# A change to a kernel

A Trainium2 kernel in raw Bass. Each change is traced through the code before it is run; then its result is given, and at the end why.

## The inputs

From the reference program:

~~~python
D_MODEL = 1024
BATCH = 1
SEQ = 1024
DEPTH = 2
DEC_BATCH = 1
DEC_SEQ = 32
PAST_LEN = 128
CHUNK = 64
N_META = 16
MIX_W = D_MODEL
ATTN_W = MIX_W // 2
LRU_W = MIX_W - ATTN_W
V_DIM = 64
N_HEADS = ATTN_W // V_DIM
QK_NOPE = 64
QK_ROPE = 32
Q_LORA = 768
KV_LORA = 256
LRU_BLOCKS = 8
LRU_BW = LRU_W // LRU_BLOCKS
LRU_C = 8.0
CONV_W = 4
D_FF = 4 * D_MODEL
ROPE_THETA = 10000.0
Q_BLOCK = 128
EPS = 1e-6
SM_SCALE = (QK_NOPE + QK_ROPE) ** -0.5
IN_SPLITS = (Q_LORA, Q_LORA + KV_LORA, Q_LORA + KV_LORA + QK_ROPE, Q_LORA + KV_LORA + QK_ROPE + LRU_W)
IN_W = Q_LORA + KV_LORA + QK_ROPE + 2 * LRU_W
kernel_name = "hybrid_streaming_mla_rglru_step"
_drawn_inputs = setup_inputs
def setup_inputs(seed: int = 0) -> dict:
    key = jax.random.key(seed)
    ks = jax.random.split(key, 27)
    f32 = jnp.float32
    def nrm(k, shape, scale):
        return jax.random.normal(k, shape, f32) * scale
    def gain(k, shape):
        return 1.0 + 0.02 * jax.random.normal(k, shape, f32)
    u = jax.random.uniform(ks[19], (DEPTH, LRU_W), f32, 0.9, 0.999)
    return {
        "x_prompt": nrm(ks[0], (BATCH, SEQ, D_MODEL), 1.0),
        "x_sample": nrm(ks[1], (DEC_BATCH, DEC_SEQ, D_MODEL), 1.0),
        "cache_ckv": nrm(ks[2], (DEPTH, DEC_BATCH, PAST_LEN, KV_LORA), 1.0),
        "cache_kpe": nrm(ks[3], (DEPTH, DEC_BATCH, PAST_LEN, QK_ROPE), 1.0),
        "state_lru_h": nrm(ks[4], (DEPTH, DEC_BATCH, LRU_W), 0.5),
        "state_conv": nrm(ks[5], (DEPTH, DEC_BATCH, CONV_W - 1, LRU_W), 1.0),
        "meta_tokens": nrm(ks[6], (N_META, D_MODEL), 1.0),
        "norm_mix_g": gain(ks[7], (DEPTH, D_MODEL)),
        "w_in": nrm(ks[8], (DEPTH, D_MODEL, IN_W), D_MODEL ** -0.5),
        "q_norm_g": gain(ks[9], (DEPTH, Q_LORA)),
        "w_uq": nrm(ks[10], (DEPTH, Q_LORA, N_HEADS * (QK_NOPE + QK_ROPE)), Q_LORA ** -0.5),
        "kv_norm_g": gain(ks[11], (DEPTH, KV_LORA)),
        "w_ukv": nrm(ks[12], (DEPTH, KV_LORA, N_HEADS * (QK_NOPE + V_DIM)), KV_LORA ** -0.5),
        "conv_w": nrm(ks[13], (DEPTH, CONV_W, LRU_W), CONV_W ** -0.5),
        "conv_b": nrm(ks[14], (DEPTH, LRU_W), 0.02),
        "w_gate_a": nrm(ks[15], (DEPTH, LRU_BLOCKS, LRU_BW, LRU_BW), LRU_BW ** -0.5),
        "b_gate_a": nrm(ks[16], (DEPTH, LRU_W), 0.02),
        "w_gate_x": nrm(ks[17], (DEPTH, LRU_BLOCKS, LRU_BW, LRU_BW), LRU_BW ** -0.5),
        "b_gate_x": nrm(ks[18], (DEPTH, LRU_W), 0.02),
        "lru_lambda": jnp.log(u) - jnp.log1p(-u),
        "attn_out_g": gain(ks[20], (DEPTH, ATTN_W)),
        "lru_out_g": gain(ks[21], (DEPTH, LRU_W)),
        "w_out": nrm(ks[22], (DEPTH, MIX_W, D_MODEL), MIX_W ** -0.5),
        "norm_mlp_g": gain(ks[23], (DEPTH, D_MODEL)),
        "w_up": nrm(ks[24], (DEPTH, D_MODEL, D_FF), D_MODEL ** -0.5),
        "w_down": nrm(ks[25], (DEPTH, D_FF, D_MODEL), D_FF ** -0.5),
        "final_norm_g": gain(ks[26], (D_MODEL,)),
    }
def setup_inputs(seed=0):
    import zlib
    import numpy as np
    out = dict(_drawn_inputs(seed))
    spreads = {}
    factors = {'q_norm_g': 4.24,
     'b_gate_a': 8.0,
     'b_gate_x': 5.473,
     'attn_out_g': 11.875,
     'lru_out_g': 11.527,
     'norm_mlp_g': 2.893,
     'final_norm_g': 7.96}
    for name, (base, spread) in spreads.items():
        noise = np.random.default_rng([zlib.crc32(name.encode()), seed]).standard_normal(out[name].shape)
        drawn = base * np.exp(spread * noise) if base else spread * noise
        out[name] = __import__('jax').numpy.asarray(drawn.astype(out[name].dtype))
    for name, factor in factors.items():
        out[name] = (out[name] * factor).astype(out[name].dtype)
    return out
~~~

## The kernel

This version passes the check below. Parts that the changes do not touch are left out, as marked.

~~~python
from contextlib import ExitStack
import numpy as np
import concourse.bass as bass
from concourse import mybir
F32 = mybir.dt.float32
F32R = mybir.dt.float32r
ALU = mybir.AluOpType
ACT = mybir.ActivationFunctionType
AX_X = mybir.AxisListType.X
P = 128
DM, SEQ, DEPTH, DEC, PAST = 1024, 1024, 2, 32, 128
NMETA, QL, KVL, ROPE, NOPE, NH, LRU, ATT, CW, DFF = 16, 768, 256, 32, 64, 8, 512, 512, 4, 4096
VD = 64
EPS = 1e-6
SM_SCALE = float((NOPE + ROPE) ** -0.5)
STREAM = NMETA + SEQ
TOK = STREAM + DEC
T = TOK + 2
CH = T // 3
KW = 1296
KCH = KW // 3
PAST_A, META2, OWN2 = TOK, TOK + PAST, TOK + PAST + NMETA
PAST_B, KEY_END = OWN2 + DEC, OWN2 + DEC + NMETA
# ... lines 24 to 32 left out
GROUPS, GT = 4, 8
NB = B_MLP + GROUPS * 2 * GT
U_XR, U_GR, U_GATE, U_CKV = [0, 1, 2, 3], [4, 5, 8, 9], [6, 10, 14, 18], [12, 13]
U_KR, U_CQ = 16, [17, 20, 21, 22, 23, 24]
U_UQ, U_K, U_V = [25, 26, 27, 28, 29, 30], 31, 35
U_OY, U_OO, U_MLP = [45 + _c for _c in range(8)], 53, 61
NU = U_MLP + GROUPS * 2 * GT
SUM_MIX, SUM_KV, SUM_Y, SUM_Q, SUM_O, SUM_MLP = 1, 2, 3, 4, 5, 6
# ... lines 41 to 45 left out
READ = {U_KR: ("kr_ev", 1)}
for _c in range(4):
    READ[U_XR[_c]] = ("xr_ev", _c + 1)
    READ[U_GR[_c]] = ("gr_ev", _c + 1)
    READ[U_GATE[_c]] = ("gate_r", _c + 1)
# ... lines 51 to 53 left out
for _c in range(2):
    READ[U_CKV[_c]] = ("ckv_ev", _c + 1)
    READ[U_UQ[_c]] = ("qr_raw", _c + 1)
for _c in range(6):
# ... lines 58 to 64 stand in the diff
for _c in range(4):
    LAST_UNIT[B_XR[_c]] = U_XR[_c]
    LAST_UNIT[B_GR[_c]] = U_GR[_c]
    LAST_UNIT[B_GATE[_c]] = U_GATE[_c] + 1
    LAST_UNIT[B_OO + _c] = U_OO + 2 * _c + 1
for _c in range(2):
    LAST_UNIT[B_CKV[_c]] = U_CKV[_c]
for _c in range(6):
# ... lines 73 to 77 left out
for _c, _m in enumerate(OY_TILES):
    LAST_UNIT[B_OY + _c] = U_OY[OY_ORDER.index(_m[-1])]
for _c in range(2 * GT * GROUPS):
    LAST_UNIT[B_MLP + _c] = U_MLP + _c
WCOLS = {b: 1024 for b in range(NB)}
for _c in range(4):
    WCOLS[B_GATE[_c]] = 256
for _c in range(6):
    WCOLS[B_UQ + _c] = 768
WCOLS[B_OY + 3] = WCOLS[B_OY + 4] = 512
V_GMIX, V_QG, V_KVG, V_CW, V_CB, V_BA, V_BX, V_LAM, V_AG, V_LG, V_MG, V_GNEXT = 0, 8, 14, 16, 32, 36, 40, 44, 48, 52, 56, 64
# ... lines 89 to 98 left out
PAIRS = ([block_pair(t, 0) for t in (0, 1, 2)] + [block_pair(t, 1) for t in (3, 0, 4, 1, 5, 2)]
         + [block_pair(6, 2), SAMPLE_PAIR] + [block_pair(t, 2) for t in (0, 7, 1, 2)] + [LAST_PAIR] + [block_pair(t, 2) for t in (3, 4, 5)])
NP = len(PAIRS)
LAG = 3
OUT_LAG = LAG + 1
MX_AT = list(range(2, 13))
# ... lines 105 to 111 stand in the diff
    return max(b for b in range(3) if Q_BANKS[b][0] <= q0)
# ... lines 113 to 161 left out
def trunk(nc, xT, wst, vec, fgain, ropeC, ropeS, ident_in, past_ckv, past_kpe, h0, conv0,
          yT, ckv_out, kpe_out, h_out, conv_out, x_scr, sum_scr):
    ctx = ExitStack()
    with ctx:
        enter = ctx.enter_context
        TB, KB = T * 4, KW * 4
        total = 6 * 4096 + 8 * TB + 16 * TB + 8 * TB + 256 + 4 * TB + 2 * KB + KB + 2 * TB + TB
        base = -(-nc.sbuf_base // 32) * 32
        enter(nc.sbuf_tensor("arena", [P, (total + 64) // 4], F32))
# ... lines 171 to 176 left out
        def place(name, region, offset, cols, dt=F32):
            return nc.alloc_sbuf_tensor_at(name, [P, cols], dt, offset=regions[region] + offset, align_bytes=8)
# ... lines 179 to 188 left out
        t1, t2, t3 = (tp[i][:, 0:T] for i in range(3))
# ... lines 190 to 193 left out
        kpe = place("kpe", "KP", 0, KW)
# ... lines 195 to 198 left out
        rs = place("rs", "RS", 0, T)
        cqh = [place(f"cqh{i}", *(("F", 2 * i * TB) if i < 2 else ("R", i * TB)), T, F32R) for i in range(6)]
        cql = [place(f"cql{i}", *(("F", (2 * i + 1) * TB) if i < 2 else ("R", (8 + i) * TB)), T, F32R) for i in range(6)]
        ckvh = [place("ckvh0", "R", 6 * TB, KW, F32R), place("ckvh1", "R", 14 * TB, KW, F32R)]
        ckvl = [place(f"ckvl{i}", "CK", i * KB, KW, F32R) for i in range(2)]
        qn, qr = tiles("qn", "X", 0, 4), tiles("qr", "X", 4, 2)
        rtmp = place("rtmp", "X", 6 * TB, T)
        kf = [place(f"kf{i}", "R", 8 * TB + i * KB, KW) for i in range(4)]
# ... lines 207 to 210 left out
        ks = [[place("keh", "R", 2 * TB, KW, F32R), place("kel", "R", 2 * TB + KB, KW, F32R)],
              [place("koh", "CK", 0, KW, F32R), place("kol", "CK", KB, KW, F32R)]]
        pd = [place(f"pd{i}", "X", 4 * TB + 1536 * i, 384) for i in range(P_RING)]
        pn = [place(f"pn{i}", "X", 4 * TB + 1536 * (P_RING + i), 384) for i in range(P_RING)]
        pl = place("pl", "X", 4 * TB + 1536 * 2 * P_RING, 64 + DEC)
        ps_ = place("psmp", "X", 4 * TB + 1536 * 2 * P_RING + 4 * (64 + DEC), DEC)
        def p_tile(g):
# ... lines 218 to 224 stand in the diff
        yl = tiles("yl", "R", 12, 4, F32R)
        oh, ol = tiles("oh", "X", 4, 4, F32R), tiles("ol", "X", 0, 4, F32R)
        osq = place("osq", "CK", 0, T)
        osqt = place("osqt", "CK", TB, T)
        msq = place("msq", "CS", TB, T)
        xmh, xml = tiles("xmh", "R", 8, 8, F32R), tiles("xml", "R", 0, 8, F32R)
        fh, fl = tiles("fh", "X", 0, 8, F32R), tiles("fl", "G", 0, 8, F32R)
        def sb(name, shape, dt=F32):
            return enter(nc.sbuf_tensor(name, shape, dt))
# ... lines 234 to 236 left out
        sp2, spw = sb("sp2", [P, 4]), sb("spw", [P, 16])
# ... lines 238 to 248 left out
        comp = nc.alloc_sbuf_tensor_at("comp", [16, 2 * TOK // 16], F32, offset=regions["KP"] + TB, align_bytes=8)
        ps = enter(nc.psum_tensor("ps", [P, 8, 512], F32))
# ... lines 251 to 255 left out
        S = {}
        for name, per in (
            ("dve_chain", DVE_CHAIN), ("raw0", 16 * NB // 2), ("raw1", 16 * NB // 2), ("w_hi", NB), ("w_lo", NB), ("mm", NU),
            ("sum", 6), ("vec_in", 16), ("small_in", 48), ("table_in", 32), ("const_in", 0), ("const_set", 0),
            *((f"x_in{m}", 16) for m in range(8)), *((f"x_load{m}", 0) for m in range(8)), ("x_out", 16 * 8), ("xg_hi", 8), ("xg_lo", 8), ("sq", 8), ("sq_sum", 7),
            ("root", 6), ("rstd", 6),
            ("xr_ev", 4), ("xr_raw", 0), ("conv", 4), ("xc_hi", 4), ("xc_lo", 4),
# ... lines 263 to 278 stand in the diff
            sem(name, per)
        block = enter(nc.Block())
        def col(c):
            return vecs[:, c:c + 1]
# ... lines 283 to 287 left out
        def sum_rest(s):
            return ps[:, 3 * s + 2, CH:CH + T - SUM_END]
        def half(e):
            return slice(64 * e, 64 * e + 64)
# ... lines 292 to 297 stand in the diff
        @block.sync
        def _(sp):
            for m in range(8):
                sp.dma_start(x[m], xT[m]).then_inc(S[f"x_load{m}"], 16)
# ... lines 302 to 306 left out
            for L in range(DEPTH):
                def w(name, k):
                    assert k > 0, name
                    sp.wait_ge(S[name], L * PER[name] + k)
                def load(b):
                    w("w_lo", b)
                    sp.dma_start(raw[b % 2][:, :], wst[L * NB + b]).then_inc(S[f"raw{b % 2}"], 16)
                if L:
# ... lines 315 to 320 stand in the diff
                sp.dma_start(h0s[:, :], h0[L]).then_inc(S["small_in"], 16)
                sp.dma_start(xs[:, :, 0:CW - 1], conv0[L]).then_inc(S["small_in"], 16)
                sp.dma_start(past[:, :, :], past_ckv[L]).then_inc(S["small_in"], 16)
# ... lines 324 to 330 stand in the diff
                def turned(h):
                    src = qr[h // 4][32 * (h % 4):32 * (h % 4) + 32, :]
                    sp.dma_start(ra[h // 2][PE_ROWS[h % 2], :], src).then_inc(S[f"ra{h // 4}"], 16)
# ... lines 334 to 346 left out
                for h in range(NH + 1):
# ... lines 348 to 364 left out
                    if h >= 1:
                        k = h - 1
                        w("s_ev", 3 * (k + 1))
                        sp.dma_start(sum_scr[k:k + 1, :], srow[64 * (k % 2):64 * (k % 2) + 1, 0:TOK]).then_inc(S["sum_out"], 16)
# ... lines 369 to 382 stand in the diff
                        sp.dma_start(raw[n][:, :], wst[L * NB + 2 * i + n]).then_inc(S[f"raw{n}"], 16)
            for m in range(8):
                sp.wait_ge(S["yout"], m + 1)
                sp.dma_start(yT[m], x[m]).then_inc(S["y_st"], 16)
            sp.wait_ge(S["y_st"], 16 * 8)
        @block.tensor
        def _(pe):
            PASSES = (("h", "h"), ("h", "l"), ("l", "h"))
            for L in range(DEPTH):
                def w(name, k):
                    assert k > 0, name
                    pe.wait_ge(S[name], L * PER[name] + k)
# ... lines 395 to 406 left out
                def product(dst, u, b, woff, rhs_h, rhs_l, ready=None):
# ... lines 408 to 410 left out
                    for k in range(n):
                        if ready:
                            ready(k)
                        for i, (a, c) in enumerate(PASSES):
                            wt = (whi if a == "h" else wlo)[b % 2][:, woff + 128 * k:woff + 128 * k + 128]
                            r = (rhs_h if c == "h" else rhs_l)[k]
                            for q in range(3):
                                mm = nc.tensor.matmul(dst(q), wt, r(q), start=(k == 0 and i == 0), stop=(k == n - 1 and i == 2))
                    mm.then_inc(S["mm"], 1)
                def tok(tile):
                    return lambda q: tile[:, q * CH:(q + 1) * CH]
# ... lines 422 to 433 stand in the diff
                    sum_of(SUM_MIX, msq)
# ... lines 435 to 440 left out
                if L == 0:
                    for k in range(8):
                        x_ready(k)
                        for c in (0, 1):
                            if k == 0:
                                w("w_lo", B_XR[c] + 2)
                            dst = to_slot(U_XR[c])
# ... lines 448 to 490 left out
                def max_step(h, s):
                    e = h % 2
                    rows = slice(0, MAX_ROWS[e])
                    if s >= 2:
                        w("mxred", h * NMX + s - 1)
# ... lines 496 to 505 stand in the diff
                            w("mxt", h)
                            w("mt_lo", h)
                    for q0, k0, n, c0 in MAXES[s][0]:
                        mm = nc.tensor.matmul(ps[:, max_bank(h, s), c0:c0 + n], qs[e][0][rows, q0:q0 + P], ks[e][0][rows, k0:k0 + n],
# ... lines 510 to 515 left out
                for j in range(4):
                    product(lambda q: ps[:, 3 * slot_of(U_K + j) + q, 0:KCH], U_K + j, B_UK, 256 * j,
                            [(lambda q, t=t: t[:, q * KCH:(q + 1) * KCH]) for t in ckvh],
                            [(lambda q, t=t: t[:, q * KCH:(q + 1) * KCH]) for t in ckvl])
                    if j >= 1:
                        max_step(0, 2 * j - 2)
                        max_step(0, 2 * j - 1)
# ... lines 523 to 535 stand in the diff
                    if t + 6 < NMX:
# ... lines 537 to 549 stand in the diff
                        w("p", gk + 1)
# ... lines 551 to 555 left out
                        mm = nc.tensor.matmul(ps[0:65, bank, c0:c0 + n], v[:, v0:v0 + 65], p_tile(gk)[:, 0:n],
                                              start=(k in FIRST), stop=(k in LAST))
                        mm.then_inc(S["pv"], 1)
                    if h < NH:
                        rows = slice(0, ALL_ROWS[e])
# ... lines 561 to 595 left out
                def mlp_group(gg, first):
                    for k in range(2 * GT):
                        u, b = U_MLP + k, B_MLP + k
                        pe.wait_ge(S["w_lo"], L * NB + gg * (2 * GT) + (b + 2))
                        if k < 2:
                            pe.wait_ge(S["res_add"], L * PER["res_add"] + gg * 8 + (7 + k))
                        else:
                            name, j = ("relu", k - 1) if k < GT + 2 else ("res_add", 8 + k - 2 - GT + 1)
                            pe.wait_ge(S[name], L * PER[name] + gg * 8 + j)
                        rh, rl = (MH, ML) if k < GT else (FH, FL)
                        for kk in range(8):
                            if first and k == 0:
                                w("xm_lo", kk + 1)
                            if k == GT:
                                pe.wait_ge(S["f_lo"], L * PER["f_lo"] + gg * GT + (kk + 1))
                            for i, (a, c) in enumerate(PASSES):
                                wt = (whi if a == "h" else wlo)[b % 2][:, 128 * kk:128 * kk + 128]
                                for q in range(3):
                                    mm = nc.tensor.matmul(ps[:, 3 * slot_of(u) + q, 0:CH], wt, (rh if c == "h" else rl)[kk](q),
                                                          start=(kk == 0 and i == 0), stop=(kk == 7 and i == 2))
                        mm.then_inc(S["mm"], 1)
# ... lines 617 to 625 stand in the diff
                mm = nc.tensor.matmul(ps[:, q, 0:CH], ones[:, :], msq[:, q * CH:(q + 1) * CH], start=True, stop=True)
            mm.then_inc(S["mm"], 1)
        @block.scalar
        def _(act):
# ... lines 630 to 641 left out
            for L in range(DEPTH):
                def w(name, k):
                    assert k > 0, name
                    act.wait_ge(S[name], L * PER[name] + k)
                def split(b):
                    w(f"raw{b % 2}", 16 * (b // 2 + 1))
                    w("mm", LAST_UNIT[b - 2] + 1)
                    n = WCOLS[b]
                    nc.scalar.activation(whi[b % 2][:, 0:n], raw[b % 2][:, 0:n], ACT.Copy).then_inc(S["w_hi"], 1)
# ... lines 651 to 677 left out
                def gelu_b(c):
                    w("g_cube", c + 1)
                    nc.scalar.activation(t2[:, :], t2[:, :], ACT.Tanh, scale=GELU_C).then_inc(S["g_tanh"], 1)
                w("vec_in", 16)
                w("spw_abs", 1)
                nc.scalar.activation(spw[:, 4:8], spw[:, 0:4], ACT.Exp, scale=-1.0).then_inc(S["spw_exp"], 1)
                split(2)
# ... lines 685 to 692 stand in the diff
                split(5)
# ... lines 694 to 785 left out
                def kslot_hi(e):
                    nc.scalar.activation(ks[e][0][KEY_ROWS[e], :], kpe[KEY_ROWS[e], :], ACT.Copy).then_inc(S["kslot_hi"], 1)
                def qn_hi(h):
                    w("qn", h // 2 + 1)
                    if h >= 2:
                        w("s", (h - 1) * NP)
                    rows = half(h % 2)
                    nc.scalar.activation(qs[h % 2][0][rows, :], qn[h // 2][rows, :], ACT.Copy).then_inc(S["qn_hi"], 1)
# ... lines 794 to 811 left out
                def o_out(h, n):
                    w("pv", h * NP + BANK_LAST[n] + 1)
                    d, r = o[h // 2], half(h % 2)
                    q0, q1 = Q_BANKS[n]
                    nc.scalar.activation(d[r, q0:q1], ps[0:64, O_BANKS[n], 0:q1 - q0], ACT.Copy).then_inc(S["o_ev"], 1)
                w("v_one", 1)
# ... lines 818 to 830 stand in the diff
                    dst = p_tile(gi)
                    w("s", gi + 1)
                    if P_BEFORE[gi] is not None:
                        w("pv", P_BEFORE[gi] + 1)
                    src = ps[:, gi % 3, :]
                    for r0, r1, c0, c1 in p_parts(i):
                        ins = nc.scalar.activation(dst[r0:r1, c0:c1], src[r0:r1, c0:c1], ACT.Exp, scale=SM_SCALE)
                    ins.then_inc(S["p"], 1)
                    for n_bank in range(3):
                        hb, ib = divmod(gi - OUT_LAG - BANK_LAST[n_bank], NP)
                        if ib == 0 and hb >= 0:
# ... lines 842 to 847 stand in the diff
                        c = Y_AT.index(i)
                        if c == 0:
                            w("y_n", 4)
                            w("q_lo", NH)
                        nc.scalar.activation(yh[c][:, :], g[c][:, :], ACT.Copy, scale=col(V_LG + c)).then_inc(S["y_hi"], 1)
# ... lines 853 to 873 stand in the diff
                        split(35 + m // 2)
                    w("res_add", m + 1)
# ... lines 876 to 882 stand in the diff
                        if not (last and L == DEPTH - 1 and k >= 2 * GT - 2):
                            b = B_MLP + k + 2
                            act.wait_ge(S["mm"], L * NU + gg * (2 * GT) + (U_MLP + k + 1))
                            act.wait_ge(S[f"raw{b % 2}"], L * PER["raw0"] + gg * (16 * GT) + 16 * (b // 2 + 1))
                            nc.scalar.activation(whi[b % 2][:, :], raw[b % 2][:, :], ACT.Copy).then_inc(S["w_hi"], 1)
                        if first and k == 0:
                            w("xm_sum", 7)
                            root(SUM_MLP, rs, DM)
                        if k < GT:
                            act.wait_ge(S["relu"], L * PER["relu"] + gg * GT + (k + 1))
                            nc.scalar.activation(msq[:, :], msq[:, :], ACT.Square).then_inc(S["f_sq"], 1)
                            act.wait_ge(S["f_sq"], L * PER["f_sq"] + gg * GT + (k + 1))
                            nc.scalar.activation(fh[k][:, :], msq[:, :], ACT.Copy).then_inc(S["f_hi"], 1)
                        elif last:
                            m = k - GT
                            w("res_add", GROUPS * 8 + m + 1)
                            if L < DEPTH - 1:
                                nc.scalar.activation(xgh[m][:, :], x[m], ACT.Copy, scale=col(V_GNEXT + m)).then_inc(S["xg_hi"], 1)
                            if m >= 2:
                                act.wait_ge(S["sq_sum"], L * 7 + 7 + (m - 1))
                            nc.scalar.activation((rs if m else msq)[:, :], x[m], ACT.Square).then_inc(S["sq"], 1)
# ... lines 904 to 911 left out
        def _(dve):
# ... lines 913 to 929 left out
            for L in range(DEPTH):
                chain = [0]
                def w(name, k):
                    assert k > 0, name
                    dve.wait_ge(S[name], L * PER[name] + k)
                def link(ins):
                    chain[0] += 1
                    ins.then_inc(S["dve_chain"], 1)
                    w("dve_chain", chain[0])
                def split(b):
                    w("w_hi", b + 1)
                    n = WCOLS[b]
                    V.tensor_tensor(wlo[b % 2][:, 0:n], raw[b % 2][:, 0:n], whi[b % 2][:, 0:n].bitcast(F32), ALU.subtract).then_inc(S["w_lo"], 1)
                def rstd(dst, n):
                    w("root", n)
                    V.reciprocal(dst[:, :], dst[:, :]).then_inc(S["rstd"], 1)
                    w("rstd", n)
                def scaled(u, dst, by, name):
                    w("mm", u + 1)
                    V.tensor_tensor(chunks(dst), slot(u), chunks(by), ALU.mult).then_inc(S[name], 1)
                def lo(dst, src, hi, name, gain=None):
                    if gain is None:
                        V.tensor_tensor(dst, src, hi.bitcast(F32), ALU.subtract).then_inc(S[name], 1)
                    else:
                        V.scalar_tensor_tensor(out=dst, in0=src, scalar=gain, in1=hi.bitcast(F32), op0=ALU.mult, op1=ALU.subtract)\
                            .then_inc(S[name], 1)
# ... lines 956 to 1012 left out
                V.scalar_tensor_tensor(out=spw[:, 0:4], in0=sp2[:, :], scalar=2.0, in1=lam, op0=ALU.mult, op1=ALU.add).then_inc(S["spw_abs"], 1)
# ... lines 1014 to 1024 left out
                V.scalar_tensor_tensor(out=sp2[:, :], in0=p_, scalar=4.0, in1=sp2[:, :], op0=ALU.mult, op1=ALU.add).then_inc(S["sp2"], 1)
                if L:
                    dve.wait_ge(S["x_out"], L * 128)
                dve.wait_ge(S["sq"], L * 8 + 8)
                dve.wait_ge(S["xg_lo"], L * 8 + 8)
# ... lines 1030 to 1039 stand in the diff
                conv(1)
                xr_out(3)
                split(5)
                conv(2)
                conv(3)
# ... lines 1045 to 1052 stand in the diff
                lru_b(0)
                split(9)
                scaled(U_GR[2], g[2], rs, "gr_ev")
                scaled(U_GR[3], g[3], rs, "gr_ev")
# ... lines 1057 to 1086 left out
                V.tensor_copy(hbuf[:, 3, 1:2], xc[3][:, TOK - 1:TOK]).then_inc(S["hid_out"], 1)
# ... lines 1088 to 1096 left out
                for c in range(2):
                    V.tensor_copy(ckv[c][:, PAST_A:META2], past[:, c, :])
                    V.tensor_copy(ckv[c][:, META2:OWN2], ckv[c][:, 0:NMETA])
                    V.tensor_copy(ckv[c][:, OWN2:PAST_B], ckv[c][:, STREAM:TOK])
                    V.tensor_copy(ckv[c][:, PAST_B:KEY_END], past[:, c, 0:NMETA])
                    ins = V.memset(ckv[c][:, KEY_END:KW], 0.0)
                ins.then_inc(S["ckv_full"], 1)
# ... lines 1104 to 1113 stand in the diff
                cq_low(0)
                cq_low(1)
# ... lines 1116 to 1133 stand in the diff
                rstd(rs, SUM_Q)
# ... lines 1135 to 1148 left out
                scaled(U_UQ[4], qn[2], rs, "qn")
                split(27)
                scaled(U_UQ[5], qn[3], rs, "qn")
# ... lines 1152 to 1174 stand in the diff
                    w("mxmm", h * NMX + s + 1)
                    for lo_, hi_, c0, n, tile, part in MAXES[s][1]:
                        ins = V.reduce_max(mxp[lo_:hi_, tile, part:part + 1], ps[lo_:hi_, max_bank(h, s), c0:c0 + n], AX_X)
                    ins.then_inc(S["mxred"], 1)
# ... lines 1179 to 1197 left out
                def divide(j):
                    w("inv_in", 32 * (j + 1))
                    w("o_ev", 3 * (2 * j + 2))
                    V.memset(o[j][:, TOK:T], 0.0)
                    V.tensor_tensor(o[j][:, 0:TOK], o[j][:, 0:TOK], rc[:, 0:TOK], ALU.mult).then_inc(S["o"], 1)
# ... lines 1203 to 1223 stand in the diff
                                sums_out(hb, n_bank)
                        if h + 1 < NH:
# ... lines 1226 to 1240 left out
                def add_up(u, m, name):
                    w("mm", u + 1)
                    xm3 = x[m].rearrange("p (c n) -> p c n", c=3)
                    V.tensor_tensor(xm3, xm3, slot(u), ALU.add).then_inc(S[name], 1)
                def add_y(i):
                    w(f"x_in{OY_ORDER[i]}", 16)
# ... lines 1247 to 1256 stand in the diff
                add_y(4)
# ... lines 1258 to 1278 stand in the diff
                def mlp_group(gg, first, last):
# ... lines 1280 to 1299 left out
                            V.tensor_tensor(xm3, xm3, slot(u), ALU.add).then_inc(S["res_add"], 1)
# ... lines 1301 to 1317 left out
        def _(pool):
# ... lines 1319 to 1321 left out
            for L in range(DEPTH):
                def w(name, k):
                    assert k > 0, name
                    pool.wait_ge(S[name], L * PER[name] + k)
                def sum_squares(acc, tmp, n, sq, out):
                    for m in range(1, n):
                        w(sq, m + 1)
                        if m > 1:
                            w(out, m - 1)
                        G.tensor_tensor(acc, acc, tmp, ALU.add).then_inc(S[out], 1)
                def cube(c):
                    w("g_sq", c + 1)
                    G.tensor_scalar(t2[:, :], t2[:, :], 0.044715, 1.0, ALU.mult, ALU.add).then_inc(S["g_poly"], 1)
# ... lines 1335 to 1351 left out
                y_add(2)
# ... lines 1353 to 1359 stand in the diff
                    pool.dma_start(kpe[r, PAST_B:KEY_END], past_kpe[L, :, 0:NMETA]).then_inc(S["kpe"], 16)
                pool.dma_start(kpe_out[L], kpe[0:ROPE, 0:TOK]).then_inc(S["kpe_out"], 16)
                w("ckv_full", 1)
# ... lines 1363 to 1366 left out
                pool.dma_start(h_out[L], hbuf[:, :, :]).then_inc(S["small_out"], 16)
                pool.dma_start(conv_out[L], cbuf[:, :, :, :]).then_inc(S["small_out"], 16)
                cq_add(5)
# ... lines 1370 to 1375 stand in the diff
                w("ra0", 64)
# ... lines 1377 to 1391 left out
                def few_shifts(h):
                    e = h % 2
                    w("mt_lo", h + 1)
                    q = q_both[e][SHIFT_ROW[e]:SHIFT_ROW[e] + 1, :].bitcast(F32).rearrange("a (h n) -> a h n", h=2)
# ... lines 1396 to 1407 stand in the diff
                        save_x(m)
# ... lines 1409 to 1416 left out
_OUTS = [("yT", (8, P, T)), ("ckv_out", (DEPTH, 2, P, TOK)), ("kpe_out", (DEPTH, ROPE, TOK)), ("h_out", (DEPTH, P, 4, 2)),
# ... lines 1418 to 1481 left out
    inv = (f32(10000.0) ** (-np.arange(0, ROPE, 2, dtype=f32) / f32(ROPE))).astype(f32)
# ... lines 1483 to 1497 left out
    yT, ckv, kpe, hs, cv = (res[f"out_{n}"] for n, _ in _OUTS)
    y = yT.reshape(DM, T).T
    ckv = ckv.reshape(DEPTH, KVL, TOK).transpose(0, 2, 1)
    kpe = kpe.transpose(0, 2, 1)
# ... lines 1502 to 1506 left out
~~~

## The check

Each version is built for the chip and then run in the instruction-level simulator with its race detector on. The run must end, and the outputs must be finite and agree with the reference within bounds. A version can fail by a data race, a semaphore race, a deadlock, NaN or inf, wrong values, a read of memory that it has not written, or a refusal by the build. The simulator fills memory that was never written with NaN and refuses most reads of bytes that still belong to an earlier tile. The race detector takes semaphore waits and drains, with what follows from them, as order. Queue order serves between TensorE's matmuls and transposes, except in the row-tile case below; on another engine it does not order a compute instruction's write after an earlier compute instruction's read, whatever the distance. It also counts as data races, when nothing orders them, two engines on one PSUM bank and 32-partition quadrant, reads included; two matmuls from different row tiles of one tiling mode into one bank and quadrant; and two Pool instructions in which different Q7 cores both read or both write the same 16 partitions, the cores being counted from each operand's start partition. A wait on an engine's compute instruction covers its earlier compute instructions. Most reads of SBUF or PSUM bytes last written under another tensor's name are refused, padding included.

## Change 1, to the kernel above

~~~diff
--- before.py
+++ after.py
@@ -58,7 +58,7 @@
     READ[U_CQ[_c]] = ("cq_ev", _c + 1)
 for _c in range(8):
     READ[U_OY[_c]] = ("oy_ev", _c + 1)
-    READ[U_OO + _c] = ("res_add", _c + 1)
+    READ[U_OO + _c] = ("oo_ev", _c + 1)
 for _c in range(10):
     READ[U_V + _c] = ("v_ev", _c + 1)
 LAST_UNIT = {}
@@ -105,7 +105,7 @@
 MX_END = MX_AT[-1] + 1
 INVERT_AT = 10
 Y_AT = [3, 6, 9, 14]
-DVE_CHAIN = 87
+DVE_CHAIN = 86
 VTILES = [P * t for t in range(10)]
 VW = 65 * NH
 def group(q0):
@@ -218,7 +218,7 @@
             kind = p_kind(g)
             buf = pd[BUF[g]] if kind == "diag" else pn[BUF[g]] if kind == "whole" else pl if kind == "last" else ps_
             return buf[:, p_offset(g % NP):]
-        rc = place("rc", "X", 4 * TB + 1536 * 8, T)
+        rc = place("rc", "R", 6 * TB, T)
         srow = place("srow", "KP", 0, T)
         o = tiles("o", "X", 0, 4)
         yh = tiles("yh", "R", 8, 4, F32R)
@@ -263,16 +263,16 @@
             ("gate_r", 4), ("gate_t", 4), ("gate_i", 4), ("root_t", 4), ("lru_w", 4), ("hid", 4),
             ("gr_ev", 4), ("g_sq", 4), ("g_cube", 4), ("g_tanh", 4), ("y", 4),
             ("ckv_ev", 2), ("ckv_sq", 2), ("ckv_sum", 1), ("ckv_n", 2), ("ckv_hi", 2), ("ckv_lo", 2),
-            ("kr_ev", 1), ("kpe_new", 1), ("kpe", 16 * 4), ("kpe_ones", 1), ("kpe_out", 16), ("kv_out", 32), ("ckv_full", 1), ("hid_out", 1), ("small_out", 32), ("g_poly", 4), ("spw_abs", 1), ("spw_exp", 1), ("sp2", 1),
+            ("kr_ev", 1), ("kpe_new", 1), ("kpe", 16 * 4), ("kpe_copy", 1), ("kpe_ones", 1), ("kpe_out", 16), ("kv_out", 32), ("ckv_full", 1), ("hid_out", 1), ("small_out", 32), ("g_poly", 4), ("spw_abs", 1), ("spw_exp", 1), ("sp2", 1),
             ("cq_ev", 6), ("cq_sq", 6), ("cq_sum", 5), ("cq_hi", 6), ("cq_lo", 6),
             ("qr_raw", 2), ("qn", 4), ("qr_ev", 2), ("qr", 2), ("ra0", 16 * 4), ("ra1", 16 * 4),
             ("y_sq", 4), ("y_sum", 3), ("y_n", 4), ("v_one", 1), ("v_ev", 10), ("kf", 4),
             ("kslot_hi", 2), ("kslot_lo", 2),
-            ("slot1_set", 2), ("p_zero", 5), ("qn_hi", NH), ("q_hi", NH), ("q_lo", NH), ("s", NH * NP), ("p", NH * NP),
+            ("slot1_set", 2), ("p_zero", 5), ("qn_hi", NH), ("q_hi", NH), ("k_hi", NH), ("q_lo", NH), ("s", NH * NP), ("p", NH * NP),
             ("pv", NH * NP), ("mxmm", NH * NMX), ("mxred", NH * NMX), ("mxc", NH), ("mxt", NH), ("mt_hi", NH), ("mt_lo", NH),
             ("aug", 32 * NH), ("aug_few", 32 * NH), ("o_ev", 3 * NH), ("s_ev", 3 * NH), ("sum_out", 16 * NH), ("sum_in", 16 * 4), ("inv", 4), ("inv_out", 16 * 4),
-            ("inv_in", 16 * NH), ("o", 4), ("o_sq", 4), ("o_sum", 3), ("o_n", 4), ("o_hi", 4), ("o_lo", 4),
-            ("y_hi", 4), ("y_lo", 4), ("oy_ev", 8), ("xm_hi", 8), ("xm_lo", 8), ("xm_sq", 8), ("xm_sum", 7),
+            ("inv_in", 16 * NH), ("o", 4), ("o_sq", 4), ("o_sum", 3), ("o_hi", 4), ("o_lo", 4),
+            ("y_hi", 4), ("y_lo", 4), ("oy_ev", 8), ("oo_ev", 8), ("xm_hi", 8), ("xm_lo", 8), ("xm_sq", 8), ("xm_sum", 7),
             ("relu", GROUPS * GT), ("f_sq", GROUPS * GT), ("f_hi", GROUPS * GT), ("f_lo", GROUPS * GT), ("res_add", 8 + GROUPS * 8),
             ("yout", 8), ("y_st", 0),
         ):
@@ -292,6 +292,8 @@
         PE_ROWS, KEY_ROWS = [slice(64, 96), slice(0, 32)], [slice(64, 97), slice(0, 64)]
         SHIFT_ROW = [96, 32]
         MAX_ROWS, ALL_ROWS = [96, P], [97, P]
+        def flat_sums(j):
+            return sum_scr[2 * j:2 * j + 2, :].rearrange("a (r n) -> (a r) n", r=8)
         def slot_parts(h):
             j, e = h // 2, h % 2
             return (qs[e], qn[j], half(e)), (qs[e], ra[j], PE_ROWS[e]), (ks[e], kf[j], half(e))
@@ -315,6 +317,9 @@
                     for n in (0, 1):
                         sp.wait_ge(S["w_lo"], L * NB + n)
                         sp.dma_start(raw[n][:, :], wst[L * NB + n]).then_inc(S[f"raw{n}"], 16)
+                load(2)
+                load(3)
+                if L:
                     sp.wait_ge(S["xg_hi"], L * 8 + 8)
                     sp.wait_ge(S["xg_lo"], L * 8 + 8)
                     sp.dma_start(vecs[:, :], vec[L]).then_inc(S["vec_in"], 16)
@@ -324,7 +329,7 @@
                 w("sum", SUM_MIX)
                 sp.dma_start(cosT[:, :], ropeC).then_inc(S["table_in"], 16)
                 sp.dma_start(sinT[:, :], ropeS).then_inc(S["table_in"], 16)
-                with sp.Fori(1, 14) as i:
+                with sp.Fori(2, 14) as i:
                     for n in (0, 1):
                         sp.wait_ge(S["w_lo"], L * NB + 2 * i + n)
                         sp.dma_start(raw[n][:, :], wst[L * NB + 2 * i + n]).then_inc(S[f"raw{n}"], 16)
@@ -369,14 +374,9 @@
                         if k % 2 == 1:
                             j = k // 2
                             w("sum_out", 16 * (k + 1))
-                            flat = sum_scr[2 * j:2 * j + 2, :].rearrange("a (r n) -> (a r) n", r=8)
-                            sp.dma_start(comp[:, :], flat).then_inc(S["sum_in"], 16)
-                            w("inv", j + 1)
-                            sp.dma_start(flat, comp[:, :]).then_inc(S["inv_out"], 16)
-                            w("inv_out", 16 * (j + 1))
-                            for e in range(2):
-                                sp.dma_start(rc[half(e), 0:TOK], sum_scr[2 * j + e:2 * j + e + 1, :].to_broadcast([64, TOK]))\
-                                    .then_inc(S["inv_in"], 16)
+                            if j:
+                                w("inv_out", 16 * j)
+                            sp.dma_start(comp[:, :], flat_sums(j)).then_inc(S["sum_in"], 16)
                 with sp.Fori(16, NB // 2) as i:
                     for n in (0, 1):
                         sp.wait_ge(S["w_lo"], L * NB + 2 * i + n)
@@ -422,12 +422,13 @@
                 def to_slot(u):
                     return lambda q: ps[:, 3 * slot_of(u) + q, 0:CH]
                 def sum_of(n, tile):
-                    if n > 1 or L:
+                    if n == 1 and L == 0:
+                        pe.wait_ge(S["const_in"], 48)
+                    else:
                         pe.wait_ge(S["root"], L * PER["root"] + n - 1)
                     for q in range(2):
                         nc.tensor.matmul(ps[:, 6 + q, :], ones[:, :], tile[:, 512 * q:512 * q + 512], start=True, stop=True)
                     nc.tensor.matmul(sum_rest(slot_of(sum_at(n, L))), ones[:, :], tile[:, SUM_END:T], start=True, stop=True).then_inc(S["sum"], 1)
-                pe.wait_ge(S["const_in"], 48)
                 XH, XL = [tok(t) for t in xgh], [tok(t) for t in xgl]
                 def mix_sum():
                     pe.wait_ge(S["sq_sum"], L * 7 + 7)
@@ -496,10 +497,12 @@
                     if s == 0:
                         w("qn_hi", h + 1)
                         w("q_hi", h + 1)
+                        w("k_hi", h + 1)
                         if h == 0:
                             w("kslot_hi", 1)
                             w("root", SUM_Q)
                         if h == 1:
+                            w("v_ev", 10)
                             w("kslot_hi", 2)
                             w("slot1_set", 2)
                         if h >= 1:
@@ -523,13 +526,13 @@
                 w("w_lo", B_UV + 2)
                 for t in range(10):
                     if t < 3:
-                        w("kf", 4)
+                        w("kf", 3)
                     else:
                         w("v_ev", t - 2)
                     c0 = VTILES[t]
                     for k in range(2):
                         for i, (a, c) in enumerate((("h", "h"), ("h", "l"), ("l", "h"))):
-                            mm = nc.tensor.matmul(ps[:, t % 3, :], (ckvh if a == "h" else ckvl)[k][:, c0:c0 + P],
+                            mm = nc.tensor.matmul(ps[:, 3 + t % 3, :], (ckvh if a == "h" else ckvl)[k][:, c0:c0 + P],
                                                   (whi if c == "h" else wlo)[B_UV % 2][:, 512 * k:512 * k + 512],
                                                   start=(k == 0 and i == 0), stop=(k == 1 and i == 2))
                     mm.then_inc(S["mm"], 1)
@@ -537,13 +540,15 @@
                         max_step(0, t + 6)
                     if t == 6:
                         max_rows(0)
-                w("v_ev", 10)
+                w("kf", 4)
                 w("kslot_lo", 1)
                 for gi in range(NH * NP + LAG):
                     h, i = divmod(gi, NP)
                     e = h % 2
                     if gi >= LAG:
                         gk = gi - LAG
+                        if gk == 0:
+                            w("v_ev", 10)
                         hk, k = divmod(gk, NP)
                         kt, _, q0, n, _ = PAIRS[k]
                         bank, c0 = o_place(q0)
@@ -617,9 +622,8 @@
                         if first and k == 0:
                             w("xm_sum", 7)
                             sum_of(SUM_MLP, msq)
-                mlp_group(0, True)
-                with pe.Fori(1, GROUPS) as gg:
-                    mlp_group(gg, False)
+                for gg in range(GROUPS):
+                    mlp_group(gg, gg == 0)
             pe.wait_ge(S["sq_sum"], DEPTH * 7 + 7)
             pe.wait_ge(S["res_add"], DEPTH * PER["res_add"])
             for q in range(3):
@@ -685,8 +689,10 @@
                 if L == 0:
                     w("xg_lo", 8)
                     nc.scalar.activation(chunks(xr[0][:, CW - 1:CW - 1 + T]), slot(U_XR[0]), ACT.Copy).then_inc(S["xr_raw"], 1)
+                    split(3)
                 root(SUM_MIX, rs, DM)
-                split(3)
+                if L:
+                    split(3)
                 split(4)
                 xc_hi(0)
                 w("sp2", 1)
@@ -818,13 +824,14 @@
                 for t in range(10):
                     w("mm", U_V + t + 1)
                     dst = v[:, VW * t:VW * (t + 1)].rearrange("p (h d) -> p h d", h=NH)[:, :, 0:64]
-                    nc.scalar.activation(dst, ps[:, t % 3, :].rearrange("p (h d) -> p h d", h=NH), ACT.Copy).then_inc(S["v_ev"], 1)
+                    nc.scalar.activation(dst, ps[:, 3 + t % 3, :].rearrange("p (h d) -> p h d", h=NH), ACT.Copy).then_inc(S["v_ev"], 1)
+                    if t == 2:
+                        w("qr", 2)
+                        qn_hi(1)
+                    if t == 4:
+                        nc.scalar.activation(spw[:, 4:8], spw[:, 0:4], ACT.Exp, scale=-1.0)
                     if t == 6:
                         shift_hi(0)
-                kslot_hi(1)
-                w("qr", 2)
-                qn_hi(1)
-                split(30)
                 w("p_zero", 5)
                 for gi in range(NH * NP):
                     h, i = divmod(gi, NP)
@@ -842,6 +849,8 @@
                             o_out(hb, n_bank)
                     if i == MX_END + 1 and h + 1 < NH:
                         shift_hi(h + 1)
+                    if h == 0 and i == MX_END + 2:
+                        split(30)
                     if i == NP - 1 and 2 <= h + 2 < NH:
                         qn_hi(h + 2)
                     if h == NH - 1 and i in Y_AT:
@@ -853,21 +862,24 @@
                 o_out(NH - 1, 2)
                 for m in range(5):
                     act.dma_start(x[m], (x_scr if L else xT)[m]).then_inc(S[f"x_in{m}"], 16)
-                for j in range(4):
-                    if j == 3:
-                        split(31)
+                def o_high(j):
                     w("o", j + 1)
+                    nc.scalar.activation(oh[j][:, :], o[j][:, :], ACT.Copy, scale=col(V_AG + j)).then_inc(S["o_hi"], 1)
+                def o_square(j):
                     if j >= 2:
                         w("o_sum", j - 1)
                     nc.scalar.activation((osqt if j else osq)[:, :], o[j][:, :], ACT.Square).then_inc(S["o_sq"], 1)
+                w("pv", NH * NP)
+                for j in range(3):
+                    o_high(j)
+                    o_square(j)
+                split(31)
+                o_high(3)
+                o_square(3)
                 split(32)
                 root(SUM_O, rs, ATT)
                 split(33)
-                for j in range(4):
-                    w("o_n", j + 1)
-                    nc.scalar.activation(oh[j][:, :], o[j][:, :], ACT.Copy, scale=col(V_AG + j)).then_inc(S["o_hi"], 1)
-                    if j == 0:
-                        split(34)
+                split(34)
                 split(35)
                 for m in range(8):
                     if m and m % 2 == 0:
@@ -876,7 +888,7 @@
                     nc.scalar.activation(xmh[m][:, :], x[m], ACT.Copy, scale=col(V_MG + m)).then_inc(S["xm_hi"], 1)
                     if m >= 2:
                         w("xm_sum", m - 1)
-                    nc.scalar.activation((rs if m else msq)[:, :], x[m], ACT.Square).then_inc(S["xm_sq"], 1)
+                    nc.scalar.activation((osq if m else msq)[:, :], x[m], ACT.Square).then_inc(S["xm_sq"], 1)
                 split(B_MLP + 1)
                 def mlp_group(gg, first, last):
                     for k in range(2 * GT):
@@ -1030,10 +1042,13 @@
                 for c in range(4):
                     link(V.memset(xr[c][:, 0:CW - 1], 0.0))
                 split(2)
-                rstd(rs, 1)
+                if L == 0:
+                    split(3)
+                rstd(rs, SUM_MIX)
                 xr_out(0)
                 xr_out(1)
-                split(3)
+                if L:
+                    split(3)
                 conv(0)
                 xr_out(2)
                 split(4)
@@ -1045,8 +1060,8 @@
                 xc_lo(0)
                 split(6)
                 scaled(U_GR[0], g[0], rs, "gr_ev")
+                scaled(U_GR[1], g[1], rs, "gr_ev")
                 split(7)
-                scaled(U_GR[1], g[1], rs, "gr_ev")
                 split(8)
                 lru_a(0)
                 xc_lo(1)
@@ -1104,10 +1119,7 @@
                 w("kpe_new", 1)
                 V.memset(kpe[:, KEY_END:KW], 0.0)
                 V.tensor_copy(kpe[:, META2:OWN2], kpe[:, 0:NMETA])
-                link(V.tensor_copy(kpe[:, OWN2:PAST_B], kpe[:, STREAM:TOK]))
-                link(V.memset(kpe[32:64, PAST_A:KW], 0.0))
-                V.memset(kpe[32:33, :], 1.0)
-                V.memset(kpe[96:97, :], 1.0).then_inc(S["kpe_ones"], 1)
+                V.tensor_copy(kpe[:, OWN2:PAST_B], kpe[:, STREAM:TOK]).then_inc(S["kpe_copy"], 1)
                 def cq_low(c):
                     w("cq_hi", c + 1)
                     lo(cql[c][:, :], cq[c][:, :], cqh[c][:, :], "cq_lo", col(V_QG + c))
@@ -1116,18 +1128,22 @@
                 w("root", SUM_Y)
                 scaled(U_CQ[4], cq[4], rs, "cq_ev")
                 split(21)
-                rstd(t3, SUM_Y)
                 cq_low(2)
                 cq_low(3)
                 scaled(U_CQ[5], cq[5], rs, "cq_ev")
                 cq_low(4)
                 cq_low(5)
                 split(22)
+                w("kpe_copy", 1)
+                link(V.memset(kpe[32:64, PAST_A:KW], 0.0))
+                V.memset(kpe[32:33, :], 1.0)
+                V.memset(kpe[96:97, :], 1.0).then_inc(S["kpe_ones"], 1)
                 w("kv_out", 32)
                 for c in range(2):
                     w("ckv_hi", c + 1)
                     lo(ckvl[c][:, :], ckv[c][:, :], ckvh[c][:, :], "ckv_lo")
                 split(23)
+                rstd(t3, SUM_Y)
                 for c in range(4):
                     V.tensor_tensor(g[c][:, :], g[c][:, :], t3[:, :], ALU.mult).then_inc(S["y_n"], 1)
                 split(24)
@@ -1152,23 +1168,30 @@
                 w("mm", U_UQ[5] + 1)
                 V.memset(v[:, :].rearrange("p (t d) -> p t d", d=65)[:, :, 64:65], 1.0).then_inc(S["v_one"], 1)
                 split(28)
-                def load_hi(h):
+                def load_q(h):
                     if h == 0:
                         w("ra0", 64)
-                        w("kf", 1)
-                    if h == 1:
-                        w("mm", U_V + 10)
-                    if h == 2:
-                        w("kf", 4)
                     if h == 4:
                         w("ra1", 64)
                     if h >= 2:
                         w("s", (h - 1) * NP)
                     if h % 2 == 1 and h >= 3:
                         V.memset(qs[1][0][32:33, :].bitcast(F32), 0.0)
-                    for dst, src, rows in slot_parts(h)[1:]:
-                        ins = V.tensor_copy(dst[0][rows, :], src[rows, :])
-                    ins.then_inc(S["q_hi"], 1)
+                    dst, src, rows = slot_parts(h)[1]
+                    V.tensor_copy(dst[0][rows, :], src[rows, :]).then_inc(S["q_hi"], 1)
+                def load_k(h):
+                    if h == 0:
+                        w("kf", 1)
+                    if h == 1:
+                        w("mm", U_V + 10)
+                    if h == 2:
+                        w("kf", 4)
+                    if h >= 2:
+                        w("s", (h - 1) * NP)
+                    dst, src, rows = slot_parts(h)[2]
+                    V.tensor_copy(dst[0][rows, :], src[rows, :]).then_inc(S["k_hi"], 1)
+                def kslot_hi(e):
+                    V.tensor_copy(ks[e][0][KEY_ROWS[e], :], kpe[KEY_ROWS[e], :]).then_inc(S["kslot_hi"], 1)
                 def max_bank(h, s):
                     return ((6, 7) if h == 0 else (3, 4))[s % 2]
                 def reduce_max(h, s):
@@ -1203,21 +1226,28 @@
                 def kslot_lo(e):
                     w("kslot_hi", e + 1)
                     lo(ks[e][1][KEY_ROWS[e], :], kpe[KEY_ROWS[e], :], ks[e][0][KEY_ROWS[e], :], "kslot_lo")
-                load_hi(0)
+                load_q(0)
+                load_k(0)
                 for s in range(NMX):
                     reduce_max(0, s)
                     if s == 3:
                         kslot_lo(0)
+                    if s == 7:
+                        load_q(1)
                 all_parts(0)
                 shift_lo(0)
                 split(29)
                 for h in range(NH):
                     for i in range(NP):
                         if i == 0 and h + 1 < NH:
-                            load_hi(h + 1)
+                            if h:
+                                load_q(h + 1)
+                            load_k(h + 1)
                             if h == 0:
+                                kslot_hi(1)
                                 kslot_lo(1)
-                                split(30)
+                        if h == 0 and i == 15:
+                            split(30)
                         for n_bank in range(3):
                             hb, ib = divmod(h * NP + i - OUT_LAG - BANK_LAST[n_bank], NP)
                             if ib == 0 and hb >= 0:
@@ -1247,10 +1277,17 @@
                     if U_OY[i] == SUM_AT[SUM_O]:
                         w("root", SUM_O)
                     add_up(U_OY[i], OY_ORDER[i], "oy_ev")
+                def o_low(j):
+                    w("o_hi", j + 1)
+                    w("o_sq", j + 1)
+                    lo(ol[j][:, :], o[j][:, :], oh[j][:, :], "o_lo", col(V_AG + j))
+                for j in range(3):
+                    o_low(j)
+                divide(3)
                 add_y(0)
-                divide(3)
                 add_y(1)
                 split(31)
+                o_low(3)
                 add_y(2)
                 split(32)
                 add_y(3)
@@ -1258,21 +1295,19 @@
                 rstd(rs, SUM_O)
                 split(33)
                 add_y(5)
-                for j in range(4):
-                    V.tensor_tensor(o[j][:, :], o[j][:, :], rs[:, :], ALU.mult).then_inc(S["o_n"], 1)
-                    if j == 0:
-                        split(34)
                 add_y(6)
-                for j in range(4):
-                    w("o_hi", j + 1)
-                    lo(ol[j][:, :], o[j][:, :], oh[j][:, :], "o_lo", col(V_AG + j))
+                split(34)
                 add_y(7)
                 split(35)
                 for m in range(8):
                     if m and m % 2 == 0:
                         split(35 + m // 2)
-                    w("oy_ev", 8)
-                    add_up(U_OO + m, m, "res_add")
+                    if m == 0:
+                        w("oy_ev", 8)
+                        w("o_sum", 3)
+                    scaled(U_OO + m, osqt, rs, "oo_ev")
+                    w("oo_ev", m + 1)
+                    V.tensor_tensor(x[m], x[m], osqt[:, :], ALU.add).then_inc(S["res_add"], 1)
                     w("xm_hi", m + 1)
                     lo(xml[m][:, :], x[m], xmh[m][:, :], "xm_lo", col(V_MG + m))
                 split(B_MLP + 1)
@@ -1353,7 +1388,7 @@
                 y_add(3)
                 cq_add(2)
                 cq_add(3)
-                w("kpe_ones", 1)
+                w("kpe_copy", 1)
                 for q in (0, 2):
                     r = slice(32 * q, 32 * q + 32)
                     pool.dma_start(kpe[r, PAST_A:META2], past_kpe[L, :, :]).then_inc(S["kpe"], 16)
@@ -1370,6 +1405,7 @@
                 def low_parts(h):
                     w("qn_hi", h + 1)
                     w("q_hi", h + 1)
+                    w("k_hi", h + 1)
                     for dst, src, rows in slot_parts(h):
                         ins = G.tensor_tensor(dst[1][rows, :], src[rows, :], dst[0][rows, :].bitcast(F32), ALU.subtract)
                     ins.then_inc(S["q_lo"], 1)
@@ -1396,12 +1432,21 @@
                     m = mt[:, :].bitcast(F32).rearrange("t (h n) -> t h n", h=2)
                     pool.dma_start(q[:, :, 0:NMETA], m[8:9, :, 0:NMETA]).then_inc(S["aug_few"], 16)
                     pool.dma_start(q[:, :, STREAM:TOK], m[9:10, :, P - DEC:P]).then_inc(S["aug_few"], 16)
+                def spread_inverse(j):
+                    w("inv", j + 1)
+                    pool.dma_start(flat_sums(j), comp[:, :]).then_inc(S["inv_out"], 16)
+                    w("inv_out", 16 * (j + 1))
+                    for e in range(2):
+                        pool.dma_start(rc[half(e), 0:TOK], sum_scr[2 * j + e:2 * j + e + 1, :].to_broadcast([64, TOK])).then_inc(S["inv_in"], 16)
                 few_shifts(0)
                 for h in range(1, NH):
                     low_parts(h)
+                    if h % 2 == 1 and h >= 3:
+                        spread_inverse((h - 3) // 2)
                     few_shifts(h)
+                spread_inverse(3)
                 sum_squares(osq[:, :], osqt[:, :], 4, "o_sq", "o_sum")
-                sum_squares(msq[:, :], rs[:, :], 8, "xm_sq", "xm_sum")
+                sum_squares(msq[:, :], osq[:, :], 8, "xm_sq", "xm_sum")
                 for m in range(8):
                     w("res_add", GROUPS * 8 + m + 1)
                     if L < DEPTH - 1:
~~~

### Trace

1. Hunks, in diff order.
   - `READ[U_OO]` moves to `oo_ev`.
   - `DVE_CHAIN` goes 87 to 86.
   - `rc` moves to R at 6·TB.
   - Semaphores `kpe_copy`, `k_hi` and `oo_ev` are added and `o_n` is dropped.
   - `flat_sums` is a new helper.
   - SP: `load(2)`, `load(3)` are issued ahead of the layer-1 `vecs` load, and the Fori starts at 2.
   - SP: the inverse spreading leaves for Pool.
   - PE: `const_in` is waited on only in the first sum. The V product moves to banks 3 to 5, with new `kf`/`v_ev` waits. The MLP groups are unrolled.
   - ACT: `split(3)`, `qn_hi(1)` and `split(30)` move, a spare Exp is added, and `oh` is made from unnormalised `o`.
   - DVE: `kslot_hi(1)` arrives, `load_hi` is split in two, the `kpe` ones move, and `rs` is applied after the OO product through `osqt`.
   - Pool: it waits on `kpe_copy`, runs `spread_inverse`, and sums through `osq`.

2. Chain count. One `link` disappears (the `kpe[:, OWN2:PAST_B]` copy) and the link on `kpe[32:64, ...]` is only moved. 87 − 1 = 86, which agrees.

3. `rc` in R. TB = 1074·4 = 4296 and KB = 5184, so `rc` covers 6TB to 7TB. `ckvh0` covers 6TB to 6TB+5184, `keh`/`kel` end at 2TB+10368, about 4.4TB, and `kf` starts at 8TB. Does a live reader of `ckvh0` remain? Its last matmuls are U_V, and `rc` is filled after `inv`, which needs whole heads of `pv`, which need `v_ev` 10. `xml[6]` writes there after `divide(3)`, through `o`, ACT, `o_hi`. Closed for the printed tiles; the lines placing `ra` and the q slots are left out.

4. V product banks. `t < 3` waits `kf` 3, that is U_K+2 = 33. If slots alternate, unit 33 sits in banks 3 to 5 and unit 34 in banks 0 to 2, which the later `w("kf", 4)` guards before S uses `gi % 3`. Head 1's maxima in banks 3 and 4 get `w("v_ev", 10)`, and `pv` gets the same at `gk == 0`. The bank of `max_rows(0)` is left out, so nothing is held against it.

5. `kpe`. The Pool DMAs write rows 0:32 and 64:96 after `kpe_copy`; the later memsets touch rows 32:64 and 96, so they are disjoint. Could ACT's `kslot_hi(0)` read row 96 early, now that `kpe` no longer implies `kpe_ones`? The ones precede DVE `split(23)`, so any ACT split of b ≥ 24, whose raw load waits on `w_lo`, carries the order. The call itself is left out. DVE's `kslot_hi(1)` follows `kslot_lo(0)`, which waits for ACT.

6. Output projection. `rs` is one factor per token, so it commutes with the product over channels. `osqt` is reused per m: `w("o_sum", 3)` covers Pool's last read at m = 0. For m ≥ 1 the wait `xm_hi` m comes from ACT after `res_add` m, which covers the read of `osqt` before it is overwritten. `ol` overlays `o`, and `o_low` waits both `o_hi` and `o_sq`. `osq` at m = 1 is rewritten after `root(SUM_O)`, hence after the sum matmul. Closed.

7. Pool's `spread_inverse(0)` at h = 3 waits `inv` 1. SP's second `comp` load waits `inv_out` 16, so `comp` is not overwritten before its store. No backward wait shows in the printed lines.

8. SP's early loads, layer 0. `load(3)` is `w("w_lo", 3)`, so it needs splits 0, 1 and 2. The printed `vecs` DMA is under `if L`, so layer 0's `vecs` must come from the left-out lines before the loop. ACT's `split(2)` waits `mm` of U_XR[0], and that product does not need the `h0` or `conv0` DMAs; ACT's wait on `spw_abs` ahead of `split(2)` is not traced here. Layer 0 likely has no cycle.

9. SP's early loads, layer 1. The new order is: raw loads 0 and 1, `load(2)`, `load(3)`, then `sp.wait_ge(S["xg_hi"], ...)`, then `sp.dma_start(vecs[:, :], vec[L]).then_inc(S["vec_in"], 16)`. What do the two loads wait for?
   - `load(2)`: `w_lo` ≥ NB + 2. Layer 0's last MLP group goes on to b = B_MLP + k + 2 for k = 14 and 15, which are the next layer's blocks 0 and 1. So NB + 2 can be reached before layer 1's `vecs` arrive.
   - `load(3)`: `w_lo` ≥ NB + 3. The third increment of layer 1 is DVE `split(2)`, which waits `w("w_hi", 3)` from ACT's `split(2)`.

10. ACT in layer 1. The printed lines are `w("vec_in", 16)`, then `w("spw_abs", 1)`, the Exp, then `split(2)`. With PER 16 the first wait is `vec_in` ≥ 32. Layer 0 supplies 16 and the other 16 come only from the `vecs` DMA, which SP issues after `load(3)`. DVE also computes `spw` from `lam`, a slice of `vecs`, ahead of its `split(2)`, and ACT waits for that too.

11. Can the cycle be broken? SP waits at `load(3)` for `w_lo` NB + 3; that needs ACT's `split(2)`; ACT waits for `vec_in` 32; that needs SP to pass `load(3)`. The Trainium skill says each engine has its own instruction stream, synchronised only by semaphores, so SP cannot pass its own wait to reach the later DMA. Another source of `vec_in` would upset the PER of 16. In the old order the `vecs` DMA preceded the Fori that loaded block 3, and its waits on `xg_hi` and `xg_lo` were met from layer 0's end. The cycle closes on every schedule.

12. Remaining items. `const_in` is waited on in the first sum of layer 0 and PE order carries it onward. The spare Exp rewrites `spw[:, 4:8]` after its use. The unrolled MLP keeps the same counts.

13. Weighing. The arithmetic and buffer moves close where the lines are printed; the left-out placements give possible races only. The layer-1 wait cycle among SP, ACT and DVE is certain, so the run is expected to stop at the start of the second layer.

Verdict before the run: it deadlocks (chance of passing: 4 in 100).

### Result

The version passed the check. It also gave the right result on a Trainium2 chip.

## Why change 1 passed

A near version failed with a data race:

~~~text
RaceCondition: Single-core race (core 0)
WRITE(rc_146) without proper synchronization with prior op WRITE(oh2_162) which is Activation instruction #450, but this WRITE is only synchronized with Activation instructions through #439. The current op is SDMA packets on SWDGE queue 0 (qPoolDynamic) engines 0,1,2,3,4,5,6,7,8,9,10,11,12,13,14,15 (#35 on engine 0).
Prior Instruction I-18566 : ACT Activation wait:S[o]>=3 out=[dt.float32r@oh2_162_set:[[1074, 128], [1, 1074]]] in=[dt.float32@o2_150_set:[[1074, 128], [1, 1074]], 0, dt.float32@vecs_set+50:[[72, 128], [1, 1]], 0] func=ActivationFunctionType.Copy  update:S[o_hi]++1
[cut]
~~~

From that version to this one:

~~~diff
--- before.py
+++ after.py
@@ -219,5 +219,5 @@
             buf = pd[BUF[g]] if kind == "diag" else pn[BUF[g]] if kind == "whole" else pl if kind == "last" else ps_
             return buf[:, p_offset(g % NP):]
-        rc = place("rc", "X", 4 * TB + 1536 * 8, T)
+        rc = place("rc", "R", 6 * TB, T)
         srow = place("srow", "KP", 0, T)
         o = tiles("o", "X", 0, 4)
~~~

`o_high` now writes `oh` from `o` before the RMS scaling, so `oh[2]` can be filled once `o` reaches 3, while `divide(3)` still needs its reciprocals through `rc`. The old kernel made `oh` only after `o_n`, hence after every divide, and that ordering protected the shared X bytes.

With TB = 4296, the old `rc` starts at 4·4296 + 12288 = 29472 in X and ends at 33768. `oh[2]` covers 25776 to 30072, so 600 bytes overlap; `oh[3]` overlaps too. The near version's message names the write of `oh2`, waiting on `S[o]>=3`, against a Pool-queue DMA into `rc`. That DMA is likely the one in `spread_inverse(3)`.

`rc = place("rc", "R", 6 * TB, T)` removes the overlap. Its new bytes belonged to `ckvh0`, whose last printed readers, the V matmuls, finish before head sums exist. `xml[6]` takes exactly those bytes later, after `divide(3)`, `o_hi` and `o_low(3)`. The aliasing comes from the code; the unordered pair comes from the message.

The forecast deadlock does not exist: `w_lo` runs one ahead of the block count, so `load(3)` needs only block 1.

The trace in hindsight. Step 9 is wrong: "The third increment of layer 1 is DVE `split(2)`". It assumed that `w_lo` equals the number of split blocks. Step 8's "splits 0, 1 and 2" has the same error. So has step 5's "any ACT split of b ≥ 24": the raw load of block 24 waits only for block 22, whose split precedes the ones, so by that argument the order holds from b = 25 on.

The printed PE code shows the offset. `mlp_group` waits for `L * NB + gg * (2 * GT) + (b + 2)`, and `w("w_lo", B_XR[c] + 2)` and `w("w_lo", B_UV + 2)` follow the same form. In the last layer, with gg = 3 and k = 15, the wait is 2·NB + 1, although ACT skips the splits at `k >= 2 * GT - 2`, leaving 2·NB blocks. The passing kernel ends, so one extra increment must exist.

Thus `w_lo` ≥ NB + 3 means layer 1's block 1 is split, which layer 0's last MLP group does at k = 15, before `vecs` is needed. Step 10 describes ACT's wait correctly. Step 11 is false where it says that `load(3)` needs ACT's `split(2)`, so its cycle does not close, and step 13's "certain" cycle falls with it. Step 3 found `rc`'s new neighbours sound, but never asked why it left X or compared it with `oh`.

To carry over. When a load is moved ahead of another on one queue, calibrate its semaphore's offset from the consumers' waits in the passing kernel, the last trip included. When a producer moves earlier, recheck every buffer that shares its bytes.
